# A change to a kernel

A Trainium2 kernel in Tile. Each change is traced through the code before it is run; then its result is given, and at the end why.

## The inputs

From the reference program:

~~~python
D_MODEL = 1024
BATCH = 1
SEQ = 2048
DEPTH = 1
N_META = 16
MIX_WIDTH = D_MODEL
POOL_WIDTH = MIX_WIDTH // 2
POOL_WINDOWS = (2, 4, 8, 16)
N_POOL_GROUPS = 4
POOL_GROUP = POOL_WIDTH // N_POOL_GROUPS
GLA_HEADS = 4
GLA_VDIM = MIX_WIDTH - POOL_WIDTH
GLA_HEAD_V = GLA_VDIM // GLA_HEADS
GLA_KDIM = GLA_VDIM // 2
GLA_HEAD_K = GLA_KDIM // GLA_HEADS
GATE_RANK = 16
GATE_NORMALIZER = 16.0
CHUNK = 64
N_GROUPS = 4
EXPERTS_PER_GROUP = 4
N_EXPERTS = N_GROUPS * EXPERTS_PER_GROUP
TOP_K_IN_GROUP = 2
EXPERT_HIDDEN = D_MODEL // 4
EPS = 1e-6
IN_COLS = POOL_WIDTH + 2 * GLA_KDIM + 2 * GLA_VDIM + GATE_RANK
SPLIT_POINTS = (POOL_WIDTH,
                POOL_WIDTH + GLA_KDIM,
                POOL_WIDTH + 2 * GLA_KDIM,
                POOL_WIDTH + 2 * GLA_KDIM + GLA_VDIM,
                POOL_WIDTH + 2 * GLA_KDIM + 2 * GLA_VDIM)
kernel_name = "hymba_pool_gla_hmoe_block"
_drawn_inputs = setup_inputs
def setup_inputs(seed: int = 0) -> dict:
    key = jax.random.key(seed)
    ks = jax.random.split(key, 20)
    n = jax.random.normal
    D = D_MODEL
    return {
        "x": n(ks[0], (BATCH, SEQ, D), jnp.float32),
        "meta_tokens": n(ks[1], (N_META, D), jnp.float32),
        "norm_mix_w": 1.0 + 0.05 * n(ks[2], (DEPTH, D), jnp.float32),
        "w_in": n(ks[3], (DEPTH, D, IN_COLS), jnp.float32) * D ** -0.5,
        "w_gate_up": n(ks[4], (DEPTH, GATE_RANK, GLA_KDIM), jnp.float32) * GATE_RANK ** -0.5,
        "b_gate": 0.1 * n(ks[5], (DEPTH, GLA_KDIM), jnp.float32),
        "gla_norm_w": 1.0 + 0.05 * n(ks[6], (DEPTH, GLA_HEAD_V), jnp.float32),
        "pool_w": n(ks[7], (DEPTH, N_POOL_GROUPS, POOL_GROUP, POOL_GROUP), jnp.float32) * POOL_GROUP ** -0.5,
        "pool_scale": 1.0 + 0.05 * n(ks[8], (DEPTH, POOL_WIDTH), jnp.float32),
        "w_out": n(ks[9], (DEPTH, MIX_WIDTH, D), jnp.float32) * MIX_WIDTH ** -0.5,
        "norm_ffn_w": 1.0 + 0.05 * n(ks[10], (DEPTH, D), jnp.float32),
        "w_router_group": n(ks[11], (DEPTH, D, N_GROUPS), jnp.float32) * D ** -0.5,
        "b_router_group": 0.01 * n(ks[12], (DEPTH, N_GROUPS), jnp.float32),
        "w_router_expert": n(ks[13], (DEPTH, D, N_EXPERTS), jnp.float32) * D ** -0.5,
        "b_router_expert": 0.01 * n(ks[14], (DEPTH, N_EXPERTS), jnp.float32),
        "w_expert_gate": n(ks[15], (DEPTH, N_EXPERTS, D, EXPERT_HIDDEN), jnp.float32) * D ** -0.5,
        "w_expert_up": n(ks[16], (DEPTH, N_EXPERTS, D, EXPERT_HIDDEN), jnp.float32) * D ** -0.5,
        "w_expert_down": n(ks[17], (DEPTH, N_EXPERTS, EXPERT_HIDDEN, D), jnp.float32) * EXPERT_HIDDEN ** -0.5,
        "final_norm_w": 1.0 + 0.05 * n(ks[18], (D,), jnp.float32),
    }
def setup_inputs(seed=0):
    import zlib
    import numpy as np
    out = dict(_drawn_inputs(seed))
    spreads = {}
    factors = {'b_router_group': 4.605, 'b_router_expert': 8.0}
    for name, (base, spread) in spreads.items():
        noise = np.random.default_rng([zlib.crc32(name.encode()), seed]).standard_normal(out[name].shape)
        drawn = base * np.exp(spread * noise) if base else spread * noise
        out[name] = __import__('jax').numpy.asarray(drawn.astype(out[name].dtype))
    for name, factor in factors.items():
        out[name] = (out[name] * factor).astype(out[name].dtype)
    return out
~~~

## The kernel

This version passes the check below. Parts that the changes do not touch are left out, as marked.

~~~python
import numpy as np
from contextlib import ExitStack
import concourse.bass as bass
import concourse.bacc as _bacc
import concourse.tile as _tile
from concourse import mybir
F32 = mybir.dt.float32
F32R = mybir.dt.float32r
BF = mybir.dt.bfloat16
I32 = mybir.dt.int32
AF = mybir.ActivationFunctionType
OP = mybir.AluOpType
AX = mybir.AxisListType
PSUM = bass.MemoryType.PSUM
DRAM = bass.MemoryType.DRAM
NT = 16
D = 1024
KB = 8
NMETA = 16
NE = 16
EPS = 1e-6
SCALE = 2.0 ** 26
CAP = 320
MEDIUM = 288
SMALL = 256
MID = 5
LARGE = 10
EARLY = 13
FIRST = 2
OOB = 4096.0
GB, RB = 6, 6
WRB = 5
def newton_rstd(nc, pool, name, ms, n, p=128, out=None):
    y = pool.tile([128, n], F32, name=f"{name}_y")[:p]
    t = pool.tile([128, n], F32, name=f"{name}_t")[:p]
    r = pool.tile([128, n], F32, name=f"{name}_r")[:p] if out is None else out
    nc.scalar.activation(y, ms, AF.Ln)
    nc.scalar.activation(y, y, AF.Exp, scale=-0.5)
    if n == 1:
        nc.vector.scalar_tensor_tensor(t, y, y, ms, op0=OP.mult, op1=OP.mult)
# ... lines 41 to 46 left out
def seed_rstd(nc, pool, ms, n, p=128):
    V = nc.vector
    y = pool.tile([128, n], F32, name="sr_y", bufs=3)[:p]
    t = pool.tile([128, n], F32, name="sr_t", bufs=3)[:p]
# ... lines 51 to 61 left out
def body(ctx, tc, I, O):
    nc = tc.nc
    V = nc.vector
    out = O["out"]
    per = ctx.enter_context(tc.tile_pool(name="per", bufs=1))
    dram = ctx.enter_context(tc.tile_pool(name="dram", bufs=1, space=DRAM))
    psum = ctx.enter_context(tc.tile_pool(name="psum", bufs=1, space=PSUM))
    raw = ctx.enter_context(tc.tile_pool(name="raw", bufs=3))
    c1 = ctx.enter_context(ExitStack())
    st = c1.enter_context(tc.tile_pool(name="st", bufs=1))
    we = c1.enter_context(tc.tile_pool(name="we", bufs=2))
    sl = c1.enter_context(tc.tile_pool(name="sl", bufs=1))
    wk = c1.enter_context(tc.tile_pool(name="wk", bufs=2))
    def bank(tag, shape=(128, 512)):
        return psum.tile(list(shape), F32, name=tag, bufs=2 if tag == "mm" else 1)
    def must_follow(ins, earlier):
        for o_ in earlier:
            tc.add_manual_dep(ins.ins, o_.ins.name,
                              mybir.DependencyInfo(mybir.DependencyClass.Sync, mybir.DependencyReason.DATA),
                              reason="rows written through indices")
    def queued_after(ins, earlier):
        tc.add_manual_dep(ins.ins, earlier.ins.name,
                          mybir.DependencyInfo(mybir.DependencyClass.NoSync, mybir.DependencyReason.DATA),
                          reason="order in the queue")
    def load_raw(src):
        r = raw.tile([128, 1024], F32, name="raw")
        nc.sync.dma_start(r, src)
        return r
    def split_scaled(hi, lo, src, s):
        return (nc.scalar.activation(hi, src, AF.Copy, scale=s),
                V.scalar_tensor_tensor(lo, src, s, hi.bitcast(F32), op0=OP.mult, op1=OP.subtract))
    def split(hi, lo, src, eng=None):
        return (nc.scalar.activation(hi, src, AF.Copy),
                (eng or V).tensor_tensor(lo, src, hi.bitcast(F32), op=OP.subtract))
    WP = [[per.tile([128, 1024], F32R, name=f"ws{k}{h}") for h in range(2)] for k in range(KB // 2)]
    WS = [[WP[k // 2][h][:, (k % 2) * 512:(k % 2) * 512 + 512] for h in range(2)] for k in range(KB)]
    WB = [[per.tile([128, 1060], F32R, name=f"wb{k}{h}") for h in range(2)] for k in range(KB)]
    nc.scalar.preload_act_table_set("natural_log_exp_and_others")
    X, R = {}, {}
    def load_x(t):
        xt = we.tile([128, KB, 128], F32, name="xt", bufs=1)
        nc.sync.dma_start(xt, I["xT"][t - 1])
        return xt
    def split_x(t, xt):
        c = slice(16 + 128 * ((t + 1) % 2), 144 + 128 * ((t + 1) % 2))
        X[t] = XH[:, :, c], XL[:, :, c]
        split(*X[t], xt)
    XM = st.tile([128, KB, 48], F32R, name="XM")
    XH = st.tile([128, KB, 272], F32R, name="XH")
    XL = st.tile([128, KB, 272], F32R, name="XL")
    vecs = per.tile([128, 3, KB], F32, name="vecs")
    nc.scalar.dma_start(vecs, I["vecs"])
    nm, nf, gn = vecs[:, 0, :], vecs[:, 1, :], vecs[:, 2, 0:1]
    ident = per.tile([128, 128], F32, name="ident")
# ... lines 116 to 118 left out
    caus_f = st.tile([128, 128], F32, name="caus_f")
# ... lines 120 to 123 left out
    def iota(name, n, step, base=0, pm=0, pool=per):
        a = pool.tile([128, n], F32, name=name)
        nc.gpsimd.iota(a, pattern=[[step, n]], base=base, channel_multiplier=pm, allow_small_or_imprecise_dtypes=True)
        return a
    iota16 = iota("iota16", 16, 1)
    FIXED = 2
    def by_expert(name, fixed, rest):
        a = sl.tile([128, 16], F32, name=name)
        nc.gpsimd.memset(a[:, :FIXED], fixed)
        nc.gpsimd.memset(a[:, FIXED:], rest)
        return a
# ... lines 135 to 141 left out
    counts = sl.tile([128, 16], F32, name="counts")
    place = per.tile([128, 16], F32, name="place")
    expert_at = per.tile([128, 16], I32, name="expert_at")
    desc4 = iota("desc4", 4, -1, base=4, pool=sl)
    tok_all = iota("tok_all", NT, 128, pm=1)
    ones_b = per.tile([128, 128], BF, name="ones_b")
    V.memset(ones_b, 1.0)
    before_b = per.tile([128, 128], BF, name="before_b")
    V.tensor_tensor(before_b, caus_f, ident, op=OP.subtract)
    sv_all = per.tile([128, NT, 8], F32, name="sv_all")
    nc.gpsimd.memset(sv_all, 0.0)
    tab = per.tile([128, 48, 8], I32, name="tab")
# ... lines 154 to 159 left out
    table = dram.tile([48 * 128, 8], I32, name="table")
    table_fill = nc.gpsimd.dma_start(table.rearrange("(p n) w -> p n w", n=48), tab)
    hn_dram = dram.tile([NT * 128, D], F32, name="hn_dram")
    oe = dram.tile([NT * 128, D], F32, name="oe")
    tab2 = dram.tile([128, 8], I32, name="tab2")
    y_dram = dram.tile([NT, 128, 512], F32, name="y_dram")
    reset = st.tile([128, 4, 64], F32, name="reset")
    V.memset(reset, 1.0)
    V.memset(reset[:, :, 0:1], 0.0)
    rstd_all = st.tile([128, NT + 1], F32, name="rstd_all")
    nrstd_all = st.tile([128, NT + 1], F32, name="nrstd_all")
    rl_all = sl.tile([128, NT, 20], F32, name="rl_all")
    r0 = st.tile([128, KB, 20], F32, name="r0")
    wgu = st.tile([17, 256], F32, name="wgu")
    bias_r = sl.tile([128, 20], F32, name="bias_r")
    wr = st.tile([128, KB, 20], F32, name="wr")
    wr2 = st.tile([128, KB, 52], F32R, name="wr2")
    pw = st.tile([128, 4, 128], F32, name="pw")
    scratch = [st.tile([128, 1536], F32, name="scr0"), st.tile([128, 1280], F32, name="scr1")]
# ... lines 179 to 182 left out
    UT = [a[:, 0:1088].rearrange("p (g t) -> p g t", g=4) for a in scratch]
    sc = st.tile([128, 4, 128], F32, name="sc")
    GA = [st.tile([17, 128], F32, name=f"ga{i}") for i in range(2)]
    S = [st.tile([128, 2, 128], F32, name=f"S{i}") for i in range(2)]
    acc = [sl.tile([128, 16], BF, name=f"acc{i}") for i in range(2)]
    rec = [sl.tile([128, 2, 8], I32, name=f"rec{i}") for i in range(3)]
# ... lines 189 to 196 left out
    def late_constants():
        nc.gpsimd.dma_start(wgu, I["wgu"])
        nc.gpsimd.dma_start(bias_r, I["rbias"].partition_broadcast(128))
        nc.gpsimd.dma_start(wr, I["wr"])
        nc.gpsimd.dma_start(pw, I["pw"])
        V.tensor_tensor(wr, wr, vecs[:, 1, :, None].to_broadcast([128, KB, 20]), op=OP.mult)
        V.tensor_tensor(pw, pw, vecs[:, 2, 1:5, None].to_broadcast([128, 4, 128]), op=OP.mult)
        V.tensor_copy(wr2[:, :, 20:32], iota16[:, None, 0:1].to_broadcast([128, KB, 12]))
        queued_after(split(wr2[:, :, 0:20], wr2[:, :, 32:52], wr)[0], marks[2])
    oe_ops, table_ops, out_ops = [], [], []
    marks = {}
    def load_rstd(t, load_after=(), square_after=None):
        n = 128 if t else NMETA
        xn = wk.tile([128, D], F32, name="xn")
        must_follow(nc.sync.dma_start(xn[:n], I["xn"][t - 1] if t else I["mn"]), load_after)
        sq = wk.tile([128, D], BF, name="sq", bufs=1)
        ss = wk.tile([128, 1], F32, name="ss")
        s_ = nc.scalar.activation(sq[:n], xn[:n], AF.Square, accum_out=ss[:n])
        if square_after:
            queued_after(s_, square_after)
        ms = wk.tile([128, 1], F32, name="ms")
        V.tensor_scalar(ms[:n], ss[:n], 1.0 / D, EPS, op0=OP.mult, op1=OP.add)
        r = newton_rstd(nc, wk, "rs", ms[:n], 1, n, rstd_all[:n, t:t + 1])
        V.tensor_scalar(nrstd_all[:n, t:t + 1], r, -1.0, None, op0=OP.mult)
    GROUPS = ((0, 0, 512), (1, 0, 512), (1, 512, 786), (1, 786, 1060))
    GROUPS_META = ((0, 0, 256), (1, 0, 264), (1, 264, 528))
    def proj_evac(t, i, p, after=None):
        def meta(dst, src):
            o_ = nc.scalar.activation(dst[:m], src[:m], AF.Copy, scale=rs)
            if after:
                must_follow(o_, after)
            V.scalar_tensor_tensor(dst[:m], src[32:48], rs, dst[:m], op0=OP.mult, op1=OP.add)
        m = 128 if t else NMETA
        rs = rstd_all[:m, t:t + 1]
        if i == 0:
            if t:
                kq = we.tile([128, 512], F32, name="kq")
                marks[t] = nc.scalar.activation(kq, p, AF.Copy, scale=rs)
                v = we.tile([128, 512], F32, name="v")
            else:
                kq = we.tile([128, 512], F32, name="kq0", tag="o2", bufs=1)
                meta(kq[:, :256], p[:, :256])
                v = wk.tile([128, 512], F32, name="v0", tag="y")
            g = we.tile([128, 16], F32, name="g") if t else kq[:, 256:272]
            G = e = None
            if t:
                G = wk.tile([128, 512], F32, name="G")
                e = we.tile([128, 512], F32, name="e", bufs=1)
# ... lines 245 to 254 left out
        if i == 1:
            nc.scalar.activation(v, p, AF.Copy, scale=rs)
            return
        a, b, o0 = (0, 258, 16) if i == 2 else (258, 512, 0)
        if i == 2:
            nc.scalar.activation(g, p[:, :16], AF.Copy, scale=rs)
        else:
            V.tensor_copy(rl_all[:, t - 1, :], p[:, 254:274])
        pr = p[:, o0:o0 + b - a]
        nc.scalar.activation(e[:, a:b], pr, AF.Exp, scale=nrstd_all[:, t:t + 1])
        V.tensor_scalar(e[:, a:b], e[:, a:b], 2.0 ** 60, 1.0, op0=OP.min, op1=OP.add)
        nc.scalar.activation(e[:, a:b], e[:, a:b], AF.Ln)
        nc.scalar.activation(e[:, a:b], e[:, a:b], AF.Exp, scale=-1.0)
        V.scalar_tensor_tensor(G[:, a:b], pr, rs, e[:, a:b], op0=OP.mult, op1=OP.mult)
    def proj_k(t, k, g, p):
# ... lines 270 to 281 left out
    def proj(t):
        for i, g in enumerate(GROUPS):
            p = bank(("mm", "mm", "m2", "mm")[i])
            for k in range(KB):
                proj_k(t, k, g, p)
            proj_evac(t, i, p)
# ... lines 288 to 292 left out
        after = None
# ... lines 294 to 305 left out
    def gla(t):
# ... lines 307 to 321 left out
        def wt(i):
            return scratch[0][:, i * 256:i * 256 + 256].rearrange("p (f t) -> p f t", f=2)[:, :, :n]
        la = wt(0)
        nc.scalar.activation(la, z, AF.Abs)
        nc.scalar.activation(la, la, AF.Exp, scale=-1.0)
        nc.scalar.activation(la, la, AF.Ln, bias=1.0)
        l2 = wt(1)
# ... lines 329 to 336 left out
        E1, E2, ke = wt(3), wt(4), wt(5)
        nc.scalar.activation(E1, b_, AF.Exp, scale=1.0 / 16.0)
        nc.scalar.activation(E2, b_, AF.Exp, scale=-1.0 / 16.0)
        if meta:
            V.tensor_mul(ke, tp[:, 0:2, :n], E2)
# ... lines 342 to 358 left out
        keT = we.tile([128, 2, 128], F32, name="keT", bufs=1)
        nc.scalar.activation(keT[:n], tk[:n], AF.Copy)
        if not meta:
            sp = bank("sp", (128, 4, 128))
            for f in range(2):
# ... lines 364 to 373 left out
        if t < NT:
# ... lines 375 to 377 left out
            if not meta:
                d2 = we.tile([128, 2], F32, name="d2")
# ... lines 380 to 390 left out
        o2 = we.tile([128, 4, 128], F32, name="o2", bufs=1)
        nc.scalar.activation(o2, o, AF.Square)
        so = we.tile([128, 4], F32, name="so")
        V.tensor_reduce(so, o2, axis=AX.X, op=OP.add)
        mo = we.tile([128, 4], F32, name="mo")
        V.tensor_scalar(mo, so, 1.0 / 128, EPS, op0=OP.mult, op1=OP.add)
        ro = newton_rstd(nc, we, "ro", mo, 4)
        y = wk.tile([128, 4, 128], F32, name="y")
# ... lines 399 to 402 left out
    def r0_part(jb):
        ps = bank("m2", (128, 256))
        for c in range(4):
            if c % 2 == 0:
                r = load_raw(I["woT"][jb, c // 2])
            h = wk.tile([128, 512], F32R, name="yh")
            l = wk.tile([128, 512], F32R, name="yL")
            queued_after(split(h, l, r[:, c % 2 * 512:c % 2 * 512 + 512])[0], marks[jb + 4])
            for d in range(2):
                k, cs = 2 * c + d, slice(d * 256, d * 256 + 256)
# ... lines 413 to 415 left out
        rt = we.tile([128, 256], F32, name="r0t", bufs=1)
# ... lines 417 to 423 left out
    def pool_weights():
        for k in range(KB):
            if k % 2 == 0:
                r = load_raw(I["wpool"][k // 2])
            split_scaled(WS[k][0], WS[k][1], r[:, k % 2 * 512:k % 2 * 512 + 512], nm[:, k:k + 1])
# ... lines 429 to 441 left out
    def load_pair(p):
        for t in (2 * p + 1, 2 * p + 2):
            split_x(t, load_x(t))
        rows = bank("tp")
        for t, c, n in ((0, 0, NMETA), (2 * p + 1, 16, 128), (2 * p + 2, 144, 128)):
            if t or not p:
                nc.tensor.transpose(rows[:, c:c + n], rstd_all[:n, t:t + 1].to_broadcast([n, 128]), ident[:n, :n])
        rb = we.tile([128, 272], F32, name="rb", bufs=1)
        c = 16 if p else 0
        nc.scalar.activation(rb[:, c:], rows[:, c:272], AF.Copy)
        X["rb"] = rb
    def load_rows(t):
        xn = wk.tile([128, D], F32, name="xn")
        nc.sync.dma_start(xn, I["xn"][t - 1])
        yl = we.tile([128, 512], F32, name="v")
        nc.sync.dma_start(yl, y_dram[t - 1])
        X[t] = xn, yl
# ... lines 459 to 475 left out
    def mix_y(t):
        yl = X[t][1]
        ty = bank("zg", (128, 4, 128))
        for b in range(4):
            nc.tensor.transpose(ty[:, b, :], yl[:, b * 128:(b + 1) * 128], ident)
        yh = wk.tile([128, 4, 128], F32R, name="yh")
        yL = wk.tile([128, 4, 128], F32R, name="yL")
        split(yh, yL, ty)
        X[t] = X[t] + (yh, yL)
    def pool_mix(t):
        if len(X[t]) == 2:
            mix_y(t)
        o = 128 * ((t + 1) % 2)
        ut = UT[(t - 1) // 2 % 2][:, :, o:o + 144]
        s2 = we.tile([128, 4, 144], F32, name="s2", tag="kq")
        V.tensor_add(s2[:, :, 2:144], ut[:, :, 2:144], ut[:, :, 1:143])
        s4 = we.tile([128, 3, 144], F32, name="s4", tag="e", bufs=1)
        V.tensor_add(s4[:, :, 4:144], s2[:, 1:4, 4:144], s2[:, 1:4, 2:142])
        s8 = we.tile([128, 2, 144], F32, name="s8", tag="keT", bufs=1)
        V.tensor_add(s8[:, :, 8:144], s4[:, 1:3, 8:144], s4[:, 1:3, 4:140])
        s16 = we.tile([128, 128], F32, name="s16", bufs=1)
        V.tensor_add(s16, s8[:, 1, 16:144], s8[:, 1, 8:136])
        pd = we.tile([128, 4, 128], F32, name="pd", tag="o2", bufs=1)
        for gi, sw in enumerate((s2[:, 0, 16:144], s4[:, 0, 16:144], s8[:, 0, 16:144], s16)):
            V.scalar_tensor_tensor(pd[:, gi, :], sw, 0.5 ** (gi + 1), ut[:, gi, 16:144], op0=OP.mult, op1=OP.subtract)
        ph = wk.tile([128, 4, 128], F32R, name="ph", tag="G")
        pl = wk.tile([128, 4, 128], F32R, name="pl", tag="y")
# ... lines 503 to 505 left out
    def out_proj(t, a):
        xn, _, yh, yL, ph, pl = X[t]
        if a == 0:
            OUT[t] = (wk.tile([128, 20], F32, name="lg"), wk.tile([128, 3], F32, name="s3"),
                      wk.tile([128, D], BF, name="sq", bufs=1))
# ... lines 511 to 524 left out
    def route_pick(t):
        T = lambda n, w, dt=F32: wk.tile([128, w], dt, name=n)
# ... lines 527 to 535 left out
        def first(out_, src, m):
            V.scalar_tensor_tensor(sc4, src, m, desc4, op0=OP.is_equal, op1=OP.mult)
            V.tensor_reduce(m4, sc4, axis=AX.X, op=OP.max)
            V.tensor_scalar(out_, sc4, m4, None, op0=OP.is_equal)
        V.tensor_reduce(gm, lg[:, 0:4], axis=AX.X, op=OP.max)
        first(ohg, lg[:, 0:4], gm)
        et = wk.tile([128, 4, 4], F32, name="et")
# ... lines 543 to 550 left out
        E = wk.tile([128, 2, 4, 4], F32, name="E")
# ... lines 552 to 555 left out
        A = T("A", 16, BF)
        V.tensor_tensor(A, Ef[:, 0], Ef[:, 1], op=OP.add)
        nc.scalar.activation(xn, xn, AF.Copy, scale=r)
        nc.scalar.dma_start(hn_dram[(t - 1) * 128:t * 128, :], xn)
        OUT[t] = lg, r, gm, m1, m2, Ef, A, xn
    def route_rest(t):
        T = lambda n, w, dt=F32: wk.tile([128, w], dt, name=n)
# ... lines 563 to 611 left out
        ix = T("ix", 2, I32)
        last = V.tensor_copy(ix, vv)
        V.scalar_tensor_tensor(den, p2, 1.0, sg, op0=OP.add, op1=OP.mult)
        V.reciprocal(w[:, 0:1], den)
# ... lines 616 to 625 left out
        for j in range(2):
# ... lines 627 to 631 left out
            table_ops.append(s_)
        oe_ops.append((-1, nc.gpsimd.dma_start(oe[i * 128:t * 128, :], xn)))
        if t == EARLY + 1:
            V.tensor_copy(acc[(i + 1) % 2], A)
        elif t < NT:
            V.tensor_tensor(acc[(i + 1) % 2], acc[i % 2], A, op=OP.add)
        V.tensor_copy(sv[:, 2:4], w)
# ... lines 639 to 648 left out
        V.tensor_copy(sv[:, 6:7], r)
        return last
    def rank_experts():
        n = NE - FIXED
        key = wk.tile([128, 16], F32, name="v16")
        V.scalar_tensor_tensor(key, counts, 16.0, iota16, op0=OP.mult, op1=OP.subtract)
        sq = wk.tile([128, 512], F32, name="sq", bufs=1)
# ... lines 656 to 664 left out
        at = wk.tile([128, 16], F32, name="t1")
        V.tensor_reduce(at[:, FIXED:], g, axis=AX.X, op=OP.add)
        V.tensor_copy(expert_at[:, FIXED:], at[:, FIXED:])
    DW = [[WB[4 + f][h][:, :1024] for h in range(2)] for f in range(2)]
# ... lines 669 to 676 left out
    def expert(e):
        if e < FIXED:
            return slice(e, e + 1)
        if e not in at_place:
            at_place[e] = nc.values_load(expert_at[0:1, e:e + 1], engines=(mybir.EngineType.SP,), min_val=0, max_val=NE - 1,
                                         skip_runtime_bounds_check_because="a permutation of the experts")
        return bass.ds(at_place[e], 1)
    def gate_slot(e, k):
        return WS[k] if e % 2 == 0 else [WB[k // 2][h][:, (k % 2) * 512:(k % 2) * 512 + 512] for h in range(2)]
    def load_chunks(n, pool=None):
        ops = []
        while len(chunks) < min(n, len(stream)):
            kind, e, i = stream[len(chunks)]
            if pool and len(chunks) % WRB % 2:
                r = pool.tile([128, 1024], F32, name="wr", bufs=WRB - 3)
            else:
                r = raw.tile([128, 1024], F32, name="raw")
            ops.append(nc.sync.dma_start(r, I["wgu_e" if kind == "g" else "wd_e"][expert(e), i][0]))
            chunks.append(r)
        return ops
    done = [0]
    def split_chunk(eng=None):
        r = chunks[done[0]]
        kind, e, i = stream[done[0]]
        done[0] += 1
        if kind == "d":
            hi, lo = DW[i]
        else:
            hi, lo = WP[i] if e % 2 == 0 else (WB[i][h][:, :1024] for h in range(2))
        return split(hi, lo, r, eng)
# ... lines 707 to 726 left out
    def rest_weights(ks):
        for k in ks:
            r = load_raw(I["wrest"][k])
            for c0, c1_, src, s in ((0, 512, r[:, :512], nm),
                                    (512, 528, wgr[:, k, :16], nm),
                                    (528, 1040, r[:, 512:1024], nm),
                                    (1040, 1060, wgr[:, k, 16:], nf)):
                ops = split_scaled(WB[k][0][:, c0:c1_], WB[k][1][:, c0:c1_], src, s[:, k:k + 1])
        return ops[:1]
# ... lines 736 to 739 left out
    for t in range(1, NT + 1):
        if 2 <= t < NT:
            split_x(t + 1, load_x(t + 1))
        if t > 2:
            proj(t)
        elif t == 1:
            gla(0)
        if 2 <= t < NT:
# ... lines 748 to 758 left out
    def before_block(b):
        out_weights((b,))
        if b == 3:
            mix_y(1)
# ... lines 763 to 765 left out
    for t in range(1, NT + 1):
        if t < NT:
            load_rows(t + 1)
        if t % 2 and t < NT - 1:
            pool_pair((t + 1) // 2)
            if t < NT - 3:
# ... lines 772 to 781 left out
        out_proj(t, 1)
        early = t % 2 and t < NT - 1
        if t > 1 and early:
            route_rest(t - 1)
        out_proj(t, 2)
        if not early:
            route_rest(t - 1)
        route_pick(t)
# ... lines 790 to 792 left out
    rank = per.tile([128, NT], F32, name="rank")
    fbase = per.tile([128, 1], F32, name="fbase")
    nbi = per.tile([128, 1], I32, name="nbi")
    def left_by(mk, j):
        sq = mk.tile([128, D // 2], F32, name="sq")
        who = sq[:, 256:512].rearrange("p (t e) -> p t e", t=NT)
        full, lev = sq[:, 112:112 + NT], sv_all[:, :, 4 + 3 * j]
        V.tensor_tensor(who, sv_all[:, :, j:j + 1].to_broadcast([128, NT, NE]), iota16[:, None, :].to_broadcast([128, NT, NE]),
                        op=OP.is_equal)
        V.tensor_tensor(who, who, place[:, None, :].to_broadcast([128, NT, NE]), op=OP.mult)
        V.tensor_reduce(full, who, axis=AX.X, op=OP.add)
        for at in (LARGE, MID):
            V.scalar_tensor_tensor(lev, full, float(at), lev, op0=OP.is_ge, op1=OP.add)
        V.tensor_scalar(lev, lev, 3.0, None, op0=OP.is_ge)
    def count_left(mk):
        sq = mk.tile([128, D // 2], F32, name="sq")
# ... lines 809 to 826 left out
    with ExitStack() as c2:
        me = c2.enter_context(tc.tile_pool(name="me", bufs=1, reuse_waits="tile"))
        mk = c2.enter_context(tc.tile_pool(name="mk", bufs=1, reuse_waits="tile"))
        xh0 = me.tile([128, KB, CAP], F32R, name="xh0")
        xl0 = me.tile([128, KB, CAP], F32R, name="xl0")
        xh1 = me.tile([128, 2, CAP], F32R, name="xh1")
        xl1 = me.tile([128, 2, CAP], F32R, name="xl1")
        XE = [[(xh0[:, k, :], xl0[:, k, :]) for k in range(KB)],
              [tuple(WB[6 + k // 3][h][:, (k % 3) * CAP:(k % 3 + 1) * CAP] for h in range(2)) for k in range(6)]
              + [(xh1[:, k, :], xl1[:, k, :]) for k in range(2)]]
        HB = me.tile([128, 2, 2 * CAP], F32R, name="HB")
        tab_e = me.tile([128, 2, 2, 8], I32, name="tab_e")
        hidden_done, evicted, low, scaled, high = [None], [None], [None], [None], [None]
        part = (0, 2, 1)
        JS = [(0, 1, 2) if e < LARGE else (0, 1) for e in range(NE)]
        FROM = [0 if e < MID else 32 if e < LARGE else 64 for e in range(NE)]
        ROWS = [(128, 128, 64 - c0) for c0 in FROM]
        COLS = [(64, 192, c0) for c0 in FROM]
        XG, RT = {0: {}, 1: {}}, {}
        def ind(out_, in_, idx, scatter, add=False):
            off = bass.IndirectOffsetOnAxis(ap=idx, axis=0)
            kw = {"compute_op": OP.add} if add else {}
            return nc.gpsimd.indirect_dma_start(
                out=out_, out_offset=off if scatter else None, in_=in_, in_offset=None if scatter else off,
                bounds_check=(out_ if scatter else in_).shape[0] - 1, oob_is_err=False, **kw)
        def col(e, j, w, f=False):
            return (tabf if f else tab)[:ROWS[e][j], NE * part[j] + e, w:w + 1]
        short = [me.tile([128, D], F32, name=f"xs{i}") for i in range(2)]
        for x in short:
            V.memset(x[64:128], 0.0)
        def row_tile(own=False):
            return mk.tile([128, D], F32, name="xr", bufs=RB) if own else me.tile([128, D], F32, name="xg", bufs=GB - 2)
        def gather(e):
            XG[e] = [row_tile(), row_tile(), short[e % 2]]
            return [ind(XG[e][j][:ROWS[e][j]], hn_dram, col(e, j, 0), False) for j in JS[e]]
        def transposes(e, k, js=None, after=None):
            js, cols, rows = js or JS[e], COLS[e], ROWS[e]
            p = bank(("tp", "zg")[k % 2])
            for j in sorted(js, key=lambda j: cols[j]):
                t_ = nc.tensor.matmul(p[:, cols[j]:cols[j] + 128], XG[e][j][:, k * 128:(k + 1) * 128], ident,
                                      start=True, stop=True, is_transpose=True, skip_group_check=True)
                if after:
                    must_follow(t_, [after])
            c0, c1_ = min(cols[j] for j in js), max(cols[j] + rows[j] for j in js)
            xh, xl = XE[e % 2][k]
            low[0] = split_scaled(xh[:, c0:c1_], xl[:, c0:c1_], p[:, c0:c1_], nf[:, k:k + 1])[1]
        def split_hidden(hb, h, c0, c1_):
            hi = hb[:, CAP:]
            nc.scalar.activation(hi[:, c0:c1_], h[:, c0:c1_], AF.Copy)
            o = max(c0, 64)
            hidden_done[0] = V.tensor_tensor(hb[:, o - 64:c1_ - 64], h[:, o:c1_], hi[:, o:c1_].bitcast(F32), op=OP.subtract)
            if c0 < 64:
                hidden_done[0] = V.tensor_tensor(hb[:, CAP - 64:CAP - c0], h[:, c0:64], hi[:, c0:64].bitcast(F32), op=OP.subtract)
        def gate_up(e, between):
            c0, c1_ = FROM[e], CAP
            for f in range(2):
                ps = []
                for b in range(2):
                    p = bank(("mm", "m2")[f * b])
                    c = slice(b * 256 + f * 128, b * 256 + f * 128 + 128)
                    for k in range(KB):
                        if k % 4 == 0:
                            between(f * 4 + b * 2 + k // 4)
                        wh, wl = gate_slot(e, k)[0][:, c], gate_slot(e, k)[1][:, c]
                        xh, xl = (x[:, c0:c1_] for x in XE[e % 2][k])
                        nc.tensor.matmul(p[:, c0:c1_], wh, xh, start=(k == 0), stop=False)
                        nc.tensor.matmul(p[:, c0:c1_], wh, xl, start=False, stop=False)
                        nc.tensor.matmul(p[:, c0:c1_], wl, xh, start=False, stop=(k == KB - 1))
                    ps.append(p)
                with tc.high_priority():
                    h = me.tile([128, CAP], F32, name="h")
                    nc.scalar.activation(h[:, c0:c1_], ps[0][:, c0:c1_], AF.Silu)
                    V.tensor_tensor(h[:, c0:c1_], ps[1][:, c0:c1_], h[:, c0:c1_], op=OP.mult)
                    split_hidden(HB[:, f], h, c0, c1_)
        gate_ops = [None] * KB
        def gate_rows(e, j, tag, between=None):
            n, p, c = ROWS[e][j], bank(tag), COLS[e][j]
            for k in range(KB):
                if between:
                    between(k)
                wh, wl = gate_slot(e, k)
                xh, xl = (x[:, c:c + n] for x in XE[e % 2][k])
                nc.tensor.matmul(p[:n], xh, wh, start=(k == 0), stop=False)
                nc.tensor.matmul(p[:n], xl, wh, start=False, stop=False)
                gate_ops[k] = nc.tensor.matmul(p[:n], xh, wl, start=False, stop=(k == KB - 1))
            return e, j, p
        def hidden_rows(e, j, p, after=None):
            n, o = ROWS[e][j], CAP + COLS[e][j]
            h = me.tile([128, CAP], F32, name="h")[:n, :256]
            nc.scalar.activation(h, p[:n, :256], AF.Silu)
            o_ = V.tensor_tensor(h, p[:n, 256:], h, op=OP.mult)
            if after:
                queued_after(o_, after)
            t = bank(("zg", "zg", "tp")[j], (128, 2, 256))
            for f in range(2):
                nc.tensor.transpose(t[:, f, :n], h[:, f * 128:f * 128 + 128], ident[:n, :n])
            high[0], hidden_done[0] = split(HB[:, :, o:o + n], HB[:, :, j * 128:j * 128 + n], t[:, :, :n])
        def add_oe(e, ins, gathers):
            for pe, o_ in oe_ops:
                if pe < 0 or (gathers and pe < e) or (not gathers and pe == 100 + e == 99 + NE):
                    must_follow(ins, [o_])
                else:
                    tc.declare_no_dep(ins.ins, o_.ins, reason="rows of other tokens")
            oe_ops.append((100 + e if gathers else e, ins))
        def down(e, js=None):
            js, rows, cols = js or JS[e], ROWS[e], COLS[e]
            ahead = e == NE - 1
            if e not in RT:
                RT[e] = short if e == LARGE else [row_tile(True) for j in JS[e]]
            tags = ("sp", "o", "ds", "m2") if e >= LARGE else ("sp", "o", "ds", "tp", "zg", "m2") if e else ("mm", "mm", "ds", "m2", "ds", "m2")
            units = [(j, a, bank(tags[2 * j + a])) for j in js for a in range(2)]
            def mms(u, f):
                j, a, p = u
                c = slice(a * 512, a * 512 + 512)
                dh, dl = DW[f][0][:, c], DW[f][1][:, c]
                o = CAP + cols[j]
                hh, hl = HB[:, f, o:o + rows[j]], HB[:, f, j * 128:j * 128 + rows[j]]
                if j < 2:
                    p = p[:rows[j]]
                    nc.tensor.matmul(p, hh, dh, start=(f == 0), stop=False)
                    nc.tensor.matmul(p, hl, dh, start=False, stop=False)
                    nc.tensor.matmul(p, hh, dl, start=False, stop=(f == 1))
                else:
                    nc.tensor.matmul(p, HB[:, f, CAP - 64:CAP + 64], dh, start=(f == 0), stop=False, skip_group_check=True)
                    nc.tensor.matmul(p[:rows[2]], hh, dl, start=False, stop=(f == 1), skip_group_check=True)
            def evac(u):
                j, a, p = u
                n, c = rows[j], slice(a * 512, a * 512 + 512)
                x, w = RT[e][j][:n, c], col(e, j, 3, True)
                if ahead:
                    V.scalar_tensor_tensor(x, p[:n], w, x, op0=OP.mult, op1=OP.add)
                    sq = mk.tile([128, D], BF, name="sq")
                    nc.scalar.activation(sq[:n, c], x, AF.Square, accum_out=SL[e % 2][:n, j, a:a + 1])
                    if (e, j) == (NE - 1, 0):
                        V.tensor_tensor(short[0][:, c], x, fw[:, c], op=OP.mult)
                else:
                    evicted[0] = nc.scalar.activation(x, p[:n], AF.Copy, scale=w)
                if j == 2:
                    V.scalar_tensor_tensor(x, p[128 - n:], w, x, op0=OP.mult, op1=OP.add)
                x = RT[e][j]
                if a and e < NE - 1:
                    add_oe(e, ind(oe, x[:n], col(e, j, 1), True, add=not ahead), False)
                if a and e and not ahead:
                    add_oe(e, ind(x[:n], oe, col(e, j, 2), False, add=True), True)
                if a and (e, j) == (NE - 1, 1):
                    for i in range(2):
                        finish_row(e, i)
            for u in units:
                mms(u, 0)
            for u in units:
                mms(u, 1)
                evac(u)
        def square(e, j, after=None):
            n = ROWS[e][j]
            sq = mk.tile([128, D], BF, name="sq")
            s_ = nc.scalar.activation(sq[:n], RT[e][j][:n], AF.Square, accum_out=SS[e % 2][:n, part[j]:part[j] + 1])
            if after:
                queued_after(s_, after)
            else:
                must_follow(s_, hidden_done)
        def scale_out(e, j, r):
            n, x = ROWS[e][j], RT[e][j]
            o_ = V.scalar_tensor_tensor(x[:n], x[:n], r[:n], fw[:n], op0=OP.mult, op1=OP.mult)
            store(e, j, x)
            return o_
        def store(e, j, x):
            s_ = ind(out, x[:ROWS[e][j]], col(e, j, 2), True)
            for o_ in out_ops:
                tc.declare_no_dep(s_.ins, o_.ins, reason="rows of other tokens")
            out_ops.append(s_)
        def finish(e, after=None):
            ms = mk.tile([128, 3], F32, name="ms", bufs=2)
            o_ = V.scalar_tensor_tensor(ms, SS[e % 2], SCALE / D, tabf.rearrange("p (j e) w -> p j e w", e=NE)[:, :, e, 4], op0=OP.mult, op1=OP.add)
            if after:
                queued_after(o_, after)
            r = seed_rstd(nc, mk, ms, 3)
            return [lambda j=j: scale_out(e, j, r[:, part[j]:part[j] + 1]) for j in JS[e]]
        def finish_row(e, j):
            n = ROWS[e][j]
            q = SL[e % 2][:n, j]
            ms = mk.tile([128, 1], F32, name="msl", bufs=3)[:n]
            V.tensor_scalar(ms, q[:, 0:1], SCALE / D, col(e, j, 4, True), op0=OP.mult, op1=OP.add)
            V.scalar_tensor_tensor(ms, q[:, 1:2], SCALE / D, ms, op0=OP.mult, op1=OP.add)
            r = seed_rstd(nc, mk, ms, 1, n)
            if (e, j) != (NE - 1, 0):
                return scale_out(e, j, r)
            x = short[0]
            nc.scalar.activation(x, x, AF.Copy, scale=r)
            store(e, j, x)
        by_place = tab.rearrange("p (j e) w -> p j e w", e=NE)
        table_by = table.rearrange("(p j e) w -> p j e w", j=3, e=NE)
        def load_places(lo, hi, which):
            must_follow(nc.sync.dma_start(by_place[:, :, lo:hi], table_by[:, :, which]), table_ops)
        def fix_words(lo, hi, at):
            n = hi - lo
            w = tabf.rearrange("p (j e) w -> p j e w", e=NE)[:, :, lo:hi]
            sq = mk.tile([128, D // 2], F32, name="sq")
            eq = sq[:, :3 * n * NE].rearrange("p (j e x) -> p j e x", j=3, e=n)
            second = sq[:, 384:384 + 3 * n].rearrange("p (j e) -> p j e", j=3)
            full = [128, 3, n, NE]
            V.tensor_tensor(eq, w[:, :, :, 5:6].to_broadcast(full), iota16[:, None, None, :].to_broadcast(full), op=OP.is_equal)
            V.tensor_tensor(eq, eq, at[:, None, None, :].to_broadcast(full), op=OP.mult)
            V.tensor_reduce(second, eq, axis=AX.X, op=OP.add)
            V.tensor_tensor(second, second, iota16[:, None, lo:hi].to_broadcast([128, 3, n]), op=OP.is_lt)
            V.scalar_tensor_tensor(by_place[:, :, lo:hi, 2], second, -OOB, w[:, :, :, 6], op0=OP.mult, op1=OP.add)
            V.tensor_scalar(second, second, OOB, -OOB, op0=OP.mult, op1=OP.add)
            V.tensor_tensor(by_place[:, :, lo:hi, 1], second, w[:, :, :, 6], op=OP.add)
        table_rows = table.rearrange("(p n) w -> p n w", n=48)
        s_ = nc.gpsimd.dma_start(tab_e, table_rows.rearrange("p (j e) w -> p j e w", e=NE)[:, 0:2, 0:2])
        must_follow(s_, table_ops[:2 * EARLY])
        for o_ in table_ops[2 * EARLY:]:
            tc.declare_no_dep(s_.ins, o_.ins, reason="other slots")
        for e in range(2):
            for j in (0, 2):
                XG[e][j] = short[e] if j == 2 else row_tile()
                ind(XG[e][j][:ROWS[e][j]], hn_dram[:EARLY * 128], tab_e[:ROWS[e][j], part[j], e, 0:1], False)
        for e in range(2):
            XG[e][1] = row_tile()
        with tc.high_priority():
            for k in range(KB):
                transposes(0, k, (0, 2), added[0])
        early = [gate_rows(0, 0, "mm"), gate_rows(0, 2, "mm", lambda k: k < 6 or transposes(1, k - 6, (0, 2)))]
        must_follow(picked[0], [gate_ops[6]])
        for k in range(4):
# ... lines 1051 to 1055 left out
        for e in range(FIXED, NE):
            load_places(e, e + 1, expert(e))
        first_rows = [ind(XG[e][1], hn_dram, col(e, 1, 0), False) for e in range(2)]
        gather(2)
        fw = mk.tile([128, D], F32, name="fw")
        must_follow(nc.sync.dma_start(fw, I["fnw"].partition_broadcast(128)), first_rows)
        SL = [mk.tile([128, 2, 2], F32, name=f"SL{i}") for i in range(2)]
        SS = [mk.tile([128, 3], F32, name=f"SS{i}") for i in range(2)]
        for i in range(2):
            V.memset(SS[i], 1.0)
        def early_rest(k):
            if k < 2:
                for op in split_chunk():
                    must_follow(op, [routed])
            if k in (1, 2):
                hidden_rows(*early[k - 1])
            if k >= 4:
                for i in range(2 * k - 8, 2 * k - 6):
                    transposes(0, i, (1,))
        early_1 = [gate_rows(1, 0, "sp"), gate_rows(1, 2, "o", early_rest)]
        fix_words(0, FIXED, iota16)
        down(0, (0, 2))
        for e in range(NE):
            def between(i):
                if e + 1 < NE and i % 2 == 0:
                    for k in range(i, i + 2):
                        transposes(e + 1, k, None if e else (1,))
                if e == 1 and i in (2, 6):
                    fix_words(*((2, 9) if i == 2 else (9, 16)), place)
                if e == 0:
                    if i == 0:
                        for op in load_chunks(10 + WRB, mk):
                            must_follow(op, first_rows)
                else:
                    if done[0] < len(stream) and (i < 2 if e == NE - 1 else i in (0, 1, 2, 3, 4, 6)):
                        gate = stream[done[0]][0] == "g"
                        for op in split_chunk():
                            if gate:
                                must_follow(op, hidden_done)
                        load_chunks(done[0] + WRB, mk)
                if e > LARGE + 1 and i == 2:
                    for scale in finish(e - 2, low[0]):
                        scaled[0] = scale()
                if e == NE - 1 and i == 1:
                    RT[e] = [row_tile(True) for j in JS[e]]
                    for j in JS[e]:
                        add_oe(e, ind(RT[e][j][:ROWS[e][j]], oe, col(e, j, 0), False), True)
            if e == NE - 1:
                first = gate_rows(e, 0, "mm", between)
                rest = []
                def between_last(k):
                    if k == 1:
                        with tc.high_priority():
                            hidden_rows(*first, scaled[0])
                    if k == 2:
                        for j in JS[e - 1]:
                            square(e - 1, j, high[0])
                        rest.extend(finish(e - 1, hidden_done[0]))
                        rest.pop(0)()
                second = gate_rows(e, 1, "mm", between_last)
                with tc.high_priority():
                    hidden_rows(*second)
                queued_after(rest[0](), hidden_done[0])
                down(e, (0,))
                down(e, (1,))
                break
            if e > 1:
                gate_up(e, between)
            else:
                late_rows = gate_rows(e, 1, "mm", between)
                for todo in (early_1 if e else []) + [late_rows]:
                    hidden_rows(*todo)
            if e + 3 < NE:
                gather(e + 3)
            late = e > LARGE
            if e > 1 and not late:
                for j in JS[e - 1]:
                    square(e - 1, j)
            down(e, None if e else (1,))
            if late:
                for j in JS[e - 1]:
                    square(e - 1, j, evicted[0])
            elif e > 1:
                for scale in finish(e - 1):
                    scale()
            if e in (3, 5):
                left_by(mk, (e - 3) // 2)
            if e == 7:
                count_left(mk)
    nb = nc.values_load(nbi[0:1, 0:1], min_val=0, max_val=NT, skip_runtime_bounds_check_because="a sum of sixteen zeros and ones")
    with tc.For_i(0, nb) as _:
        with ExitStack() as c3:
            fk = c3.enter_context(tc.tile_pool(name="fk", bufs=1))
            rinit = fk.tile([128, 8], I32, name="rinit")
            rif = rinit.bitcast(F32)
            V.memset(rinit, 0)
            V.memset(rinit[:, 1:2], int(OOB))
            V.memset(rif[:, 6:7], 1.0)
            nc.gpsimd.dma_start(tab2, rinit)
            rc = fk.tile([128, NT, 8], I32, name="rc2")
            rf = rc.bitcast(F32)
            for c in range(2):
                V.tensor_copy(rc[:, :, c], tok_all)
                V.tensor_copy(rf[:, :, 2 + c], sv_all[:, :, c])
                V.tensor_copy(rf[:, :, 4 + c], sv_all[:, :, 2 + c])
                V.tensor_copy(rf[:, :, 6 + c], sv_all[:, :, 5 + c])
            ixf = fk.tile([128, NT], F32, name="ixf")
            in_ = fk.tile([128, NT], F32, name="in_")
            V.tensor_scalar(ixf, rank, fbase, None, op0=OP.subtract)
            V.tensor_scalar(in_, ixf, 0.0, None, op0=OP.is_ge)
            V.tensor_mul(in_, in_, sv_all[:, :, 4])
            V.tensor_scalar(in_, in_, -1.0e6, 1.0e6, op0=OP.mult, op1=OP.add)
            ixi = fk.tile([128, NT], I32, name="ixi")
            V.scalar_tensor_tensor(ixi, ixf, 0.0, in_, op0=OP.max, op1=OP.add)
            V.tensor_scalar(fbase, fbase, 128.0, None, op0=OP.add)
            for t in range(NT):
                nc.gpsimd.indirect_dma_start(
                    out=tab2, out_offset=bass.IndirectOffsetOnAxis(ap=ixi[:, t:t + 1], axis=0),
                    in_=rc[:, t, :], in_offset=None, bounds_check=127, oob_is_err=False)
            ti = fk.tile([128, 8], I32, name="ti")
            tf = ti.bitcast(F32)
            nc.gpsimd.dma_start(ti, tab2)
            x = fk.tile([128, D], F32, name="fx")
            nc.gpsimd.indirect_dma_start(
                out=x, out_offset=None, in_=hn_dram, in_offset=bass.IndirectOffsetOnAxis(ap=ti[:, 0:1], axis=0),
                bounds_check=NT * 128 - 1, oob_is_err=False)
            cw = fk.tile([128, 16], F32, name="cw")
            cv = fk.tile([128, 16], F32, name="cv")
            V.tensor_scalar(cw, iota16, tf[:, 2:3], tf[:, 4:5], op0=OP.is_equal, op1=OP.mult)
            V.tensor_scalar(cv, iota16, tf[:, 3:4], tf[:, 5:6], op0=OP.is_equal, op1=OP.mult)
            V.tensor_add(cw, cw, cv)
            V.tensor_scalar(cw, cw, tf[:, 7:8], None, op0=OP.mult)
            xT = fk.tile([128, KB, 128], F32, name="fxT")
            for k in range(KB):
                p = bank(("tp", "zg")[k % 2])
                nc.tensor.transpose(p[:, :128], x[:, k * 128:(k + 1) * 128], ident)
                nc.scalar.activation(xT[:, k, :], p[:, :128], AF.Copy, scale=nf[:, k:k + 1])
            for e in range(16):
                wg = fk.tile([128, KB, 512], F32, name="fwg", bufs=2)
                for k in range(KB):
                    nc.sync.dma_start(wg[:, k, :], I["wgu_e"][e, k // 2, :, k % 2 * 512:k % 2 * 512 + 512])
                wd = fk.tile([128, 2, D], F32, name="fwd", bufs=2)
                nc.sync.dma_start(wd, I["wd_e"][e].rearrange("f p d -> p f d"))
                hT = fk.tile([128, 2, 128], F32, name="fhT", bufs=2)
                for f in range(2):
                    ps = []
                    for b in range(2):
                        p = bank(("mm", "m2")[f * b])
                        for k in range(KB):
                            c0 = b * 256 + f * 128
# ... lines 1206 to 1215 left out
            ft = fk.tile([128, D], F32, name="ft")
            ss = fk.tile([128, 1], F32, name="fss")
# ... lines 1218 to 1257 left out
def kernel(**inputs):
# ... lines 1259 to 1261 left out
    for name, a in layout(inputs).items():
        arrays[f"in_{name}_dram"] = a
        aps[name] = nc.dram_tensor(f"in_{name}_dram", a.shape, mybir.dt.from_np(a.dtype), kind="ExternalInput").ap()
    out = nc.dram_tensor("out_0_dram", (1, NT * 128, D), F32, kind="ExternalOutput").ap()
# ... lines 1266 to 1271 left out
~~~

## The check

Each version is built for the chip and then run in the instruction-level simulator with its race detector on. The run must end, and the outputs must be finite and agree with the reference within bounds. A version can fail by a data race, a semaphore race, a deadlock, NaN or inf, wrong values, a read of memory that it has not written, or a refusal by the build. The simulator fills memory that was never written with NaN and refuses most reads of bytes that still belong to an earlier tile. Tile gives a tile its slot at its first write; tiles of one tag take their slots in the order in which the code first writes them, while other ready work may be reordered; a deadlock over slots is found when the kernel is built.

## Change 1, to the kernel above

~~~diff
--- before.py
+++ after.py
@@ -928,7 +928,7 @@
                 else:
                     tc.declare_no_dep(ins.ins, o_.ins, reason="rows of other tokens")
             oe_ops.append((100 + e if gathers else e, ins))
-        def down(e, js=None):
+        def down(e, js=None, behind=None):
             js, rows, cols = js or JS[e], ROWS[e], COLS[e]
             ahead = e == NE - 1
             if e not in RT:
@@ -965,7 +965,13 @@
                     V.scalar_tensor_tensor(x, p[128 - n:], w, x, op0=OP.mult, op1=OP.add)
                 x = RT[e][j]
                 if a and e < NE - 1:
-                    add_oe(e, ind(oe, x[:n], col(e, j, 1), True, add=not ahead), False)
+                    stored = behind() if behind and j == JS[e][-1] else None
+                    to_oe = ind(oe, x[:n], col(e, j, 1), True, add=not ahead)
+                    if stored:
+                        queued_after(to_oe, stored)
+                    elif behind or e == LARGE:
+                        queued_after(to_oe, oe_ops[-1][1])
+                    add_oe(e, to_oe, False)
                 if a and e and not ahead:
                     add_oe(e, ind(x[:n], oe, col(e, j, 2), False, add=True), True)
                 if a and (e, j) == (NE - 1, 1):
@@ -1128,14 +1134,22 @@
             if e + 3 < NE:
                 gather(e + 3)
             late = e > LARGE
+            amid = MID < e < LARGE
             if e > 1 and not late:
-                for j in JS[e - 1]:
+                for j in JS[e - 1][:2 if amid else 3]:
                     square(e - 1, j)
-            down(e, None if e else (1,))
+            def store_last():
+                square(e - 1, JS[e - 1][-1], evicted[0])
+                n, last = len(out_ops), oe_ops[-1][1]
+                for scale in finish(e - 1):
+                    scale()
+                queued_after(out_ops[n], last)
+                return out_ops[-1]
+            down(e, None if e else (1,), store_last if amid else None)
             if late:
                 for j in JS[e - 1]:
                     square(e - 1, j, evicted[0])
-            elif e > 1:
+            elif e > 1 and not amid:
                 for scale in finish(e - 1):
                     scale()
             if e in (3, 5):
~~~

### Trace

Step 1. The diff, hunk by hunk.
- Signature: `down(e, js=None, behind=None)`. No buffer is touched.
- `evac`: before the scatter into `oe`, `behind()` may run. The scatter, now `to_oe`, gets a NoSync edge to the returned store or to `oe_ops[-1][1]`. Touched: RT tiles (tag `xr`), DRAM `oe`, the gpsimd queue.
- Main loop: `amid = MID < e < LARGE` gives e = 6, 7, 8, 9. Squares before `down` are cut by `[:2 if amid else 3]`. `store_last` does the last square, `finish(e - 1)` and the stores inside `down`. Touched, among others: the RT tiles (tag `xr`), `sq`, `SS`, `ms`, `sr_*`, DRAM `out`.
- Tail: `finish(e - 1)` after `down` is skipped for `amid`.

Step 2. Is each expert squared and stored exactly once? JS is (0,1,2) for e < 10 and (0,1) from 10 on.
- e = 5: `square(4, 0..2)`, then `finish(4)` after `down`.
- e = 6: `square(5,0)` and `square(5,1)` before `down`, and `square(5, 2, ...)` in `store_last`, since `JS[5][-1]` is 2. Then `finish(5)`.
- e = 9 handles expert 8 likewise.
- e = 10: `amid` is false, so `JS[9][:3]` squares all three and `elif e > 1 and not amid` finishes 9.
- e = 11: `late` squares expert 10, and its finish comes at e = 12 through `finish(e - 2, low[0])`.

No expert from 1 on is missed or doubled.

Step 3. Does `behind()` run once per `down`? Its guard sits under `if a and e < NE - 1`, with `behind and j == JS[e][-1]`. For e = 6..9, units run (0,0),(0,1),(1,0),(1,1),(2,0),(2,1), so only the last unit calls it. `e` in `store_last` is the current loop value because the call is immediate. `evicted[0]` was set a few lines earlier by the Copy of (e,2,a=1), because `ahead` is false. It is not None.

Step 4. Are SS columns complete before `finish(e - 1)` reads them? At e = 6, SS[1] gets part[0]=0 and part[1]=2 before `down`, and part[2]=1 in `store_last`. The `scalar_tensor_tensor(ms, SS[e % 2], ...)` is written after all three, so Tile orders the ACT accumulator writes before the DVE read. Rows 64 and above in the short column are covered by `V.memset(SS[i], 1.0)`. SS[1] is next written by `square(7,·)` at e = 8, after the reader. This closes.

Step 5. Does the square of (e-1,2) read finished data? `RT[e-1][2]` was filled by evac in `down(e-1)` and then by the accumulating gather `ind(x[:n], oe, ..., add=True)`. The latter is a Tile-tracked write to the tile. Dropping `must_follow(s_, hidden_done)` in the `after` path drops no wait that the data needs: `hidden_done` writes HB, which the square does not touch. The NoSync edge to `evicted[0]` joins two ACT instructions on different RT tiles, and so does not stand in for a data wait.

Step 6. Slots of `xr`: RB = 6. In `down(6)`, RT[6] takes three and RT[5] holds three, so RT[4] must be free. Its stores came after `down(5)`. In `down(7)`, RT[7] takes the slots of RT[5], whose stores are issued in `down(6)`. Could store 5 depend on RT[7]? It needs the gather of (5,2), the squares and DVE work, all earlier. For e = 10, `RT[e] = short` takes no `xr` slot. RT[11] takes two, with RT[9] stored after `down(10)`. No slot cycle appears.

Step 7. Other single slots. `sq` has one buffer: `square(e-1,0)`, `(e-1,1)`, then `(e-1,2)` in code order. Its last write is queued behind the Copy of (e,2,1). `left_by` at e = 5 and `count_left` at e = 7 take the tag after their own `down`. The body of `count_left` is partly left out, but it stays after `square(6,2)` and before `square(7,0)`. `ms` has bufs=2 and `seed_rstd` tiles 3; their users keep code order. No new persistent tile is made.

Step 8. Can the new queue edges close a cycle? At e = 6:
- `to_oe(0)` follows `oe_ops[-1]`, the gather (5,2).
- `to_oe(1)` follows gather (6,0).
- In `store_last`, `last` is gather (6,1), and `out_ops[n]`, the store of (5,0), follows it. `n` is taken before the scales append, so it is the first new store.
- `to_oe(2)` follows `out_ops[-1]`, the store of (5,2).

Every edge points from a later instruction to an earlier one. The store of (5,2) needs `scale_out`, SS, the last square and the Copy of (6,2,1). None of these needs `to_oe(2)` or the gather (6,2). The DVE add into x for j = 2 precedes `x = RT[e][j]` and the call. The acyclic order closes this.

Step 9. PSUM: do `tp`, `zg`, `m2` get held? The (6,2) units use `zg` and `m2`. Their readers, the ACT Copy and the DVE add, come before `store_last`, so nothing in it delays the release by dependence.

Step 10. Is a NoSync edge standing where a completion wait is needed? The Trainium skill states that two DMAs on one queue are not ordered in completion.
- `to_oe(2)` and the store of (5,2) touch `oe`/RT[6][2] and `out`/RT[5][2]: disjoint.
- The store of (5,0) reads RT[5][0], while gather (6,1) writes RT[6][1] and reads `oe`: disjoint.
- `to_oe(1)` and gather (6,0) share `oe`. This pair was already given `declare_no_dep` as rows of other tokens, and an added edge does not weaken it.

Gathers still `must_follow` every scatter with pe < e, and scatters of the same e touch different tokens.

Step 11. That last pair now receives both `queued_after` and, inside `add_oe`, `declare_no_dep`. Would the builder object? The printed lines do not show a refusal. If the declaration cancelled the edge, only queue placement would change, since step 10 found no data resting on it.

Step 12. e = LARGE: `behind` is None, `stored` is None, and `e == LARGE` queues after gather (9,2), then after gather (10,0). `short` in `down(10)` is written by evac after the transposes of expert 9, its last expert reader. For e < 6 and e > 10 both branches are skipped. At e = 0 `e == LARGE` is false, so `oe_ops[-1]` is never read there.

Step 13. x after the scatter: `to_oe` reads x and then the gather accumulates into x. Code order is kept, so Tile still holds the write behind the read, even though the scatter now sits behind a store. The stores among themselves keep `declare_no_dep` for distinct output rows, and every out row is stored as before. `add=not ahead` is unchanged.

Step 14. Weighing. The change moves one square of each of experts 5 to 8 later and their stores earlier and adds backward queue edges. The riskiest new access is the square and scale of RT[e-1][2] in the middle of `down(e)`, against the accumulating DMA that fills it. It is closed by the tracked write of `ind(x[:n], oe, col(e, j, 2), False, add=True)` issued in `down(e-1)`. The residual risk is the builder's handling of an edge both added and declared absent. The forecast is that the version passes.

Verdict before the run: it passes the check (chance of passing: 84 in 100).

### Result

The version failed with a data race.

~~~text
RaceCondition: Single-core race (core 0)
READ(xr_10756) without proper synchronization with prior op WRITE(xr_10756) that updates DMASW5_49 to 304, but this READ only waited on DMASW5_49 >= 288. Both are SDMA packets (numbered per (queue, engine) ring, over the whole run, in the order their producers registered them): prior is packets on SWDGE queue 0 (qPoolDynamic) engines 0,1,2,3,4,5,6,7,8,9,10,11,12,13,14,15 (#149 on engine 0); current is packets on SWDGE queue 0 (qPoolDynamic) engines 0,1,2,3,4,5,6,7,8,9,10,11,12,13,14,15 (#153 on engine 0): same ring (engine 0), but no packet from #149 up to (not including) #153 carries DMB, and [cut]
Prior Instruction I-10849 :  PL DMACopy wait:S[DVE_49]>=2224 out=[dt.float32@xr_10756_set:[[1024, 32], [1, 1024]]] in=[dt.float32@oe_164_set:[[1024, 2048], [1, 1024]], dt.int32@tab_155_set+178:[[384, 32], [1, 1]], R[Pool_val_2047_10847]] queue=qPoolDynamic mode=Copy oob_is_err=False cce_op=AluOpType.add single_packet=False ant_dge_precooked=False  update:S[DMASW5_49]+=16
Current Instruction I-10846 :  PL DMACopy wait:S[DMASW1_49]>=304 out=[dt.float32@oe_164_set:[[1024, 2048], [1, 1024]]] in=[dt.float32@xr_10756_set:[[1024, 32], [1, 1024]], dt.int32@tab_155_set+177:[[384, 32], [1, 1]], R[Pool_val_2047_10844]] queue=qPoolDynamic mode=Copy oob_is_err=False cce_op=AluOpType.add single_packet=False ant_dge_precooked=False  update:S[DMASW1_49]+=16
~~~

## Trying a fix

The tab offsets name the pair: 178 = 8*22 + 2 and 177 = 8*22 + 1, with 22 = 16*part[2] + 6. Prior I-10849 is the gather of (6,2), packet #149; current I-10846 is its own `to_oe`, packet #153, though traced first. The message is cut after "DMB, and". In `add_oe`, `pe < e` is false for that scatter, so `declare_no_dep` drops every dependency of the pair, the one on `x` included. Only queue placement kept the read ahead of the write. `queued_after(to_oe, stored)` delays the scatter and lets the gather overtake; step 13 is wrong. The same dependency is dropped for the other units and for `e == LARGE`. The gather needs an edge to its own scatter; `add_oe` supplies it for all, without the conflicting declaration.

~~~diff
--- before.py
+++ after.py
@@ -924,5 +924,5 @@
         def add_oe(e, ins, gathers):
             for pe, o_ in oe_ops:
-                if pe < 0 or (gathers and pe < e) or (not gathers and pe == 100 + e == 99 + NE):
+                if pe < 0 or (gathers and pe <= e) or (not gathers and pe == 100 + e == 99 + NE):
                     must_follow(ins, [o_])
                 else:
~~~

With `pe <= e`, each gather waits for the completion of its expert's earlier scatters, its own included, so it can no longer add into `x` before `to_oe` reads it. For (6,2) this means three scatters. The new edges run from later code to earlier code, no tile is added, and the stores keep the places the change gave them. The remaining risk is a different schedule exposing a second unordered pair; a slot deadlock looks unlikely. Chance of passing: 88 in 100.

The patched version passed the check.

The run confirms that ordering each gather behind its expert's scatters removes the race; it was not run on a chip. The patch adds more order than needed: for experts 1 to 14, `pe <= e` makes the gathers after the first tile's wait for same-expert scatters from other tiles too, even where the change added no edge. "its own included" fails for expert 15, whose gathers have no scatter of their own.

## Why change 1 failed

Within one ring a later write comes after an earlier read, but a read after a write needs a wait; the message applies this. Before the change the scatter's earlier place protected the pair, not a dependency.

By the code only the checker objects. In `fix_words`, words 1 and 2 differ by `OOB` = 4096 and `oe` has 2048 rows, so at most one of the two is in range and no row of x is both read by the scatter and written by its gather, if `oob_is_err=False` skips the others. If so, the patch satisfies the check and changes no value on a chip.

The trace in hindsight. Step 13 went wrong: "Code order is kept, so Tile still holds the write behind the read, even though the scatter now sits behind a store." It took for granted that Tile kept the dependency on x, although `add_oe` was printed and sends the just-appended scatter of the same e and j to its `else` branch.

Step 11 looked at such a declaration, but only between `to_oe(1)` and the previous gather, and concluded "only queue placement would change". It relied on step 10, which did not ask about a scatter and its own gather. For the checker, placement was what protected that pair: on one ring, the Trainium skill's page on DMA says, an earlier descriptor has finished reading when a later one completes. Step 14 then left as residual risk only the builder's handling of an edge both added and declared absent, and so passed over this pair.

Asking what still held the gather behind `to_oe` once only `to_oe` was delayed would have shown the fault.

To carry over. When a queue edge delays an instruction, list every later access to the tiles that it touches and check whether a `declare_no_dep` between the two instructions, even one given for another tensor, has removed the tile's dependency too.
